# A change to a kernel

A Trainium2 kernel in Tile. Each change is traced through the code before it is run; then its result is given, and at the end why.

## The reference

~~~python
import jax, jax.numpy as jnp
from jax import lax
import numpy as np
D_MODEL = 2048
BATCH = 1
SEQ = 512
DEPTH = 1
DEC_BATCH = 8
DEC_SEQ = 1
PAST_LEN = 4096
PAGE_SIZE = 128
MIX_DIM = D_MODEL
CONV_DIM = MIX_DIM // 2
CONV_GROUPS = 16
CONV_WIDTH = 3
GLA_HEADS = 4
GLA_V_DIM = MIX_DIM - CONV_DIM
GLA_QK_DIM = GLA_V_DIM // 2
GLA_DK = GLA_QK_DIM // GLA_HEADS
GLA_DV = GLA_V_DIM // GLA_HEADS
GATE_RANK = 16
GATE_TAU = 16.0
GLA_CHUNK = 64
D_FF = 5632
EPS = 1e-6
_S1 = CONV_DIM
_S2 = _S1 + CONV_DIM
_S3 = _S2 + CONV_DIM
_S4 = _S3 + GLA_QK_DIM
_S5 = _S4 + GLA_QK_DIM
_S6 = _S5 + GLA_V_DIM
_S7 = _S6 + GLA_V_DIM
IN_COLS = _S7 + GATE_RANK
kernel_name = "hybrid_shortconv_gla_convffn_step"
def rmsnorm(x, g):
    xf = x.astype(jnp.float32)
    var = jnp.mean(xf * xf, axis=-1, keepdims=True)
    return (xf * lax.rsqrt(var + EPS) * g.astype(jnp.float32)).astype(x.dtype)
def causal_dwconv(u, prev, w):
    full = jnp.concatenate([prev.astype(u.dtype), u], axis=1)
    L = u.shape[1]
    y = full[:, 0:L] * w[0]
    for tap in range(1, CONV_WIDTH):
        y = y + full[:, tap:tap + L] * w[tap]
    return y, full[:, -(CONV_WIDTH - 1):]
def pick_chunk(L):
    return GLA_CHUNK if L % GLA_CHUNK == 0 else L
def gla_chunked(q, k, v, logf, s0, chunk):
    B, L, H, DK = q.shape
    DV = v.shape[-1]
    n = L // chunk
    def blocks(t):
        return jnp.moveaxis(t.reshape((B, n, chunk) + t.shape[2:]), 1, 0)
    mask = jnp.tril(jnp.ones((chunk, chunk), dtype=bool))[None, :, :, None, None]
    def step(S, inp):
        qc, kc, vc, gc = inp
        b = jnp.cumsum(gc, axis=1)
        inter = jnp.einsum('bihk,bhkv->bihv', qc * jnp.exp(b), S)
        diff = b[:, :, None] - b[:, None, :]
        decay = jnp.exp(jnp.where(mask, diff, -jnp.inf))
        A = jnp.einsum('bihk,bjhk,bijhk->bhij', qc, kc, decay)
        intra = jnp.einsum('bhij,bjhv->bihv', A, vc)
        bC = b[:, -1]
        kdec = kc * jnp.exp(bC[:, None] - b)
        S_new = jnp.exp(bC)[..., None] * S + jnp.einsum('bjhk,bjhv->bhkv', kdec, vc)
        return S_new, inter + intra
    s_fin, o = lax.scan(step, s0, (blocks(q), blocks(k), blocks(v), blocks(logf)))
    o = jnp.moveaxis(o, 0, 1).reshape(B, L, H, DV)
    return o, s_fin
def mixer(xn, conv_prev, gla_prev, w_in, conv_w, gate_w2, gate_b, gla_norm_g, w_out, chunk):
    Bn, L, _ = xn.shape
    proj = xn @ w_in
    bg, cg, hin, q, k, v, og, glr = jnp.split(proj, [_S1, _S2, _S3, _S4, _S5, _S6, _S7], axis=-1)
    cu, conv_new = causal_dwconv(cg * hin, conv_prev, conv_w)
    ya = bg * cu
    f32 = jnp.float32
    logf = jax.nn.log_sigmoid((glr @ gate_w2 + gate_b).astype(f32)) / GATE_TAU
    qh = q.astype(f32).reshape(Bn, L, GLA_HEADS, GLA_DK) * (GLA_DK ** -0.5)
    kh = k.astype(f32).reshape(Bn, L, GLA_HEADS, GLA_DK)
    vh = v.astype(f32).reshape(Bn, L, GLA_HEADS, GLA_DV)
    lf = logf.reshape(Bn, L, GLA_HEADS, GLA_DK)
    o, s_new = gla_chunked(qh, kh, vh, lf, gla_prev.astype(f32), chunk)
    var = jnp.mean(o * o, axis=-1, keepdims=True)
    o = o * lax.rsqrt(var + EPS) * gla_norm_g.astype(f32).reshape(GLA_HEADS, GLA_DV)
    yb = (o.reshape(Bn, L, GLA_V_DIM) * jax.nn.silu(og.astype(f32))).astype(xn.dtype)
    out = jnp.concatenate([ya, yb], axis=-1) @ w_out
    return out, conv_new, s_new
def conv_ffn(xn, prev, w_up, conv_w, conv_b, w_down):
    u, v = jnp.split(xn @ w_up, 2, axis=-1)
    cu, new = causal_dwconv(u, prev, conv_w)
    h = jax.nn.silu(cu + conv_b) * v
    return h @ w_down, new
def trunk(x, conv_prev, gla_prev, ffn_prev, norm_mix_g, w_in, conv_w, gate_w2, gate_b,
          gla_norm_g, w_out, norm_ffn_g, w_up, ffn_conv_w, ffn_conv_b, w_down, final_norm_g):
    chunk = pick_chunk(x.shape[1])
    convs, glas, ffns = [], [], []
    for l in range(DEPTH):
        m, c_new, s_new = mixer(rmsnorm(x, norm_mix_g[l]), conv_prev[l], gla_prev[l], w_in[l],
                                conv_w[l], gate_w2[l], gate_b[l], gla_norm_g[l], w_out[l], chunk)
        x = x + m
        f, f_new = conv_ffn(rmsnorm(x, norm_ffn_g[l]), ffn_prev[l], w_up[l], ffn_conv_w[l],
                            ffn_conv_b[l], w_down[l])
        x = x + f
        convs.append(c_new)
        glas.append(s_new)
        ffns.append(f_new)
    return rmsnorm(x, final_norm_g), jnp.stack(convs), jnp.stack(glas), jnp.stack(ffns)
def setup_inputs(seed: int = 0) -> dict:
    key = jax.random.key(seed)
    ks = jax.random.split(key, 20)
    nrm = jax.random.normal
    f32 = jnp.float32
    return {
        "x_prompt": nrm(ks[0], (BATCH, SEQ, D_MODEL), f32),
        "x_sample": nrm(ks[1], (DEC_BATCH, DEC_SEQ, D_MODEL), f32),
        "state_conv": nrm(ks[2], (DEPTH, DEC_BATCH, CONV_WIDTH - 1, CONV_DIM), f32),
        "state_gla": 0.5 * nrm(ks[3], (DEPTH, DEC_BATCH, GLA_HEADS, GLA_DK, GLA_DV), f32),
        "state_ffn_conv": nrm(ks[4], (DEPTH, DEC_BATCH, CONV_WIDTH - 1, D_FF), f32),
        "norm_mix_g": 1.0 + 0.02 * nrm(ks[5], (DEPTH, D_MODEL), f32),
        "w_in": nrm(ks[6], (DEPTH, D_MODEL, IN_COLS), f32) * D_MODEL ** -0.5,
        "conv_w": nrm(ks[7], (DEPTH, CONV_WIDTH, CONV_DIM), f32) * CONV_WIDTH ** -0.5,
        "gate_w2": nrm(ks[8], (DEPTH, GATE_RANK, GLA_QK_DIM), f32) * GATE_RANK ** -0.5,
        "gate_b": 0.1 * nrm(ks[9], (DEPTH, GLA_QK_DIM), f32),
        "gla_norm_g": 1.0 + 0.02 * nrm(ks[10], (DEPTH, GLA_V_DIM), f32),
        "w_out": nrm(ks[11], (DEPTH, MIX_DIM, D_MODEL), f32) * MIX_DIM ** -0.5,
        "norm_ffn_g": 1.0 + 0.02 * nrm(ks[12], (DEPTH, D_MODEL), f32),
        "w_up": nrm(ks[13], (DEPTH, D_MODEL, 2 * D_FF), f32) * D_MODEL ** -0.5,
        "ffn_conv_w": nrm(ks[14], (DEPTH, CONV_WIDTH, D_FF), f32) * CONV_WIDTH ** -0.5,
        "ffn_conv_b": 0.02 * nrm(ks[15], (DEPTH, D_FF), f32),
        "w_down": nrm(ks[16], (DEPTH, D_FF, D_MODEL), f32) * D_FF ** -0.5,
        "final_norm_g": 1.0 + 0.02 * nrm(ks[17], (D_MODEL,), f32),
    }
def reference(x_prompt, x_sample, state_conv, state_gla, state_ffn_conv, norm_mix_g, w_in,
              conv_w, gate_w2, gate_b, gla_norm_g, w_out, norm_ffn_g, w_up, ffn_conv_w,
              ffn_conv_b, w_down, final_norm_g):
    dt = x_prompt.dtype
    zero_conv = jnp.zeros((DEPTH, BATCH, CONV_WIDTH - 1, CONV_DIM), dt)
    zero_gla = jnp.zeros((DEPTH, BATCH, GLA_HEADS, GLA_DK, GLA_DV), jnp.float32)
    zero_ffn = jnp.zeros((DEPTH, BATCH, CONV_WIDTH - 1, D_FF), dt)
    y_prompt, conv_p, gla_p, ffn_p = trunk(
        x_prompt, zero_conv, zero_gla, zero_ffn, norm_mix_g, w_in, conv_w, gate_w2, gate_b,
        gla_norm_g, w_out, norm_ffn_g, w_up, ffn_conv_w, ffn_conv_b, w_down, final_norm_g)
    y_sample, conv_s, gla_s, ffn_s = trunk(
        x_sample, state_conv, state_gla, state_ffn_conv, norm_mix_g, w_in, conv_w, gate_w2,
        gate_b, gla_norm_g, w_out, norm_ffn_g, w_up, ffn_conv_w, ffn_conv_b, w_down, final_norm_g)
    return (y_prompt, y_sample, conv_p, gla_p, ffn_p, conv_s, gla_s, ffn_s)
_drawn_inputs = setup_inputs
def setup_inputs(seed=0):
    import zlib
    import numpy as np
    out = dict(_drawn_inputs(seed))
    spreads = {}
    factors = {'gla_norm_g': 8.0, 'norm_ffn_g': 2.92, 'ffn_conv_b': 6.702, 'final_norm_g': 2.827}
    for name, (base, spread) in spreads.items():
        noise = np.random.default_rng([zlib.crc32(name.encode()), seed]).standard_normal(out[name].shape)
        drawn = base * np.exp(spread * noise) if base else spread * noise
        out[name] = __import__('jax').numpy.asarray(drawn.astype(out[name].dtype))
    for name, factor in factors.items():
        out[name] = (out[name] * factor).astype(out[name].dtype)
    return out
~~~

## The kernel

This version passes the check below. Parts that the changes do not touch are left out, as marked.

~~~python
from collections import deque
from contextlib import ExitStack
import concourse.bass as bass
import concourse.tile as tile
from concourse import mybir
from concourse.masks import make_identity
from concourse._compat import with_exitstack
F32 = mybir.dt.float32
F32R = mybir.dt.float32r
U8 = mybir.dt.uint8
AF = mybir.ActivationFunctionType
ALU = mybir.AluOpType
PSUM = bass.MemoryType.PSUM
DRAM = bass.MemoryType.DRAM
P = 128
D = 2048
KD = D // P
NP = 512
NS = 8
T = NP + NS
HT = T // 2
# ... lines 22 to 24 left out
FF = 5632
NF = FF // P
# ... lines 27 to 38 left out
):
# ... lines 40 to 42 left out
    w_in, w_out, w_up, w_down = w_in[0], w_out[0], w_up[0], w_down[0]
    cp = ctx.enter_context(tc.tile_pool(name="consts", bufs=1))
    wp = ctx.enter_context(tc.tile_pool(name="weights", bufs=3))
    tp = ctx.enter_context(tc.tile_pool(name="tmp", bufs=8))
    dp = ctx.enter_context(tc.tile_pool(name="scratch", bufs=1, space=DRAM))
# ... lines 48 to 71 left out
    def tmp():
        return tp.tile([P, T + 2], F32, tag="t", name="t")
    def two(ap):
        return ap.rearrange("p (a b) -> p a b", a=2)
# ... lines 76 to 94 left out
    def split(src, hi, lo, scale=None):
        if scale is None:
            nc.scalar.activation(hi, src, AF.Copy)
            nc.vector.tensor_tensor(lo, src, hi.bitcast(F32), op=ALU.subtract)
        else:
            nc.scalar.activation(hi, src, AF.Copy, scale=scale)
            nc.vector.scalar_tensor_tensor(
                lo, src, scale, hi.bitcast(F32), op0=ALU.mult, op1=ALU.subtract
            )
    def halves(t):
        return t[:, :HT], t[:, HT:T]
    def mm3(outs, lhs, acts, first, last):
        wh, wl = lhs
        xh, xl = acts
# ... lines 109 to 115 stand in the diff
            return
        while queue:
            try:
                next(queue[0])
                return
            except StopIteration:
                queue.popleft()
    def drain():
        while soon or queue:
            tick()
    def new_mm():
        return [mmp.tile([P, 512], F32, tag="mm", name="mm") for _ in range(2)]
    def span(ps, w, acts, k0, pk0, nk, nkt):
        outs = [x[:, :HT] for x in ps]
        for k in range(k0, k0 + nk):
            mm3(outs, (w[0][:, k - pk0, :], w[1][:, k - pk0, :]), acts[k], k == 0, k == nkt - 1)
    def group(w, c0, acts):
        ps = new_mm()
        ws = [piece(w, k0, 8, c0, P) for k0 in (0, 8)]
# ... lines 135 to 140 stand in the diff
    ones = cp.tile([P, P], F32, name="ones")
    nc.vector.memset(ones, 1.0)
    eps_t = cp.tile([P, 1], F32, name="eps_t")
    nc.vector.memset(eps_t, EPS)
    actx = ctx.enter_context(ExitStack())
    bigA = actx.enter_context(tc.tile_pool(name="bigA", bufs=1, side="right"))
    bctx = ctx.enter_context(ExitStack())
    b12p = bctx.enter_context(tc.tile_pool(name="b12", bufs=1))
    def pair_tiles(pool, tag):
        return [pool.tile([P, T], F32R, tag=f"{tag[0]}{s}{tag[1:]}", name=tag[0] + s) for s in "hl"]
    xa, xw = [], {}
    for k in range(KD):
        if k < KD // 2:
            if k % 2 == 0:
                b11 = pair_tiles(bigA, f"b{k // 2}")
                b12 = pair_tiles(b12p, f"c{k // 2}")
            xa.append([(halves(x)[k % 2], halves(y)[k % 2]) for x, y in zip(b11, b12)])
        else:
            xw[0, k], xw[1, k] = pair_tiles(bigA, f"x{k}")
            xa.append([halves(xw[i, k]) for i in range(2)])
    xT_d = dp.tile([KD, P, T], F32, name="xT_d")
    x1_d = dp.tile([KD, P, T], F32, name="x1_d")
# ... lines 163 to 168 stand in the diff
    stc = cp.tile([P, 8, 16], F32, name="stc")
    stf = cp.tile([P, NF, 16], F32, name="stf")
    R = cp.tile([P, T], F32, name="R")
    glr = cp.tile([P, T], F32, tag="glr", name="glr")[:32, :]
    gmix, gffn, gb, gng, cw = (
        par[:, 0:16], par[:, 16:32], par[:, 32:36], par[:, 36:44], par[:, 44:68]
    )
    fcw, fcb = parf[:, 0 : 3 * NF], parf[:, 3 * NF : 4 * NF]
    def ptt(out, a, b, op):
        nc.gpsimd.tensor_tensor(out, a, b, op=op)
    def newton(r, v, t, eng):
        eng.tensor_tensor(t, r, r, op=ALU.mult)
        eng.tensor_tensor(t, t, v, op=ALU.mult)
        eng.tensor_scalar(t, t, -0.5, 1.5, op0=ALU.mult, op1=ALU.add)
        eng.tensor_tensor(r, r, t, op=ALU.mult)
    def rsqrt(src, n, v, r, t, eng):
        nc.scalar.activation(v, src, AF.Identity, scale=1.0 / n, bias=eps_t)
        nc.scalar.activation(r, v, AF.Ln)
        nc.scalar.activation(r, r, AF.Exp, scale=-0.5)
# ... lines 188 to 403 left out
    def bank():
# ... lines 405 to 408 left out
    def conv_tap(c, z, w, taps, j, bias=None):
        tap = w[:, 2 * taps + j : 2 * taps + j + 1]
# ... lines 411 to 414 left out
    def conv_rest(c, z, w, taps, j, st):
        tap = lambda i: w[:, i * taps + j : i * taps + j + 1]
        for i in (1, 0):
            nc.vector.scalar_tensor_tensor(
                c[:, :NP], z[:, i : i + NP], tap(i), c[:, :NP], op0=ALU.mult, op1=ALU.add
            )
            nc.vector.scalar_tensor_tensor(
                c[:, NP:T], st[:, i::2], tap(i), c[:, NP:T], op0=ALU.mult, op1=ALU.add
            )
# ... lines 424 to 442 left out
        nc.scalar.activation(out, out, AF.Exp, scale=-0.5)
# ... lines 444 to 446 left out
        for _ in rsqrt_rest(rsqrt_sums(src), n, out):
            pass
    zp = actx.enter_context(tc.tile_pool(name="zpads", bufs=1, side="right"))
    yt1 = actx.enter_context(tc.tile_pool(name="yt1", bufs=1, side="right"))
# ... lines 451 to 455 left out
    def next_z():
        zcount[0] += 1
        return zpad[zcount[0] % 2]
    def keep_last(z, j, n, new_p, new_s, get=None):
        jj = j % n
        if jj == 0:
            last[0] = zp.tile([P, 10, n], F32, tag=f"last{n}", name="last", bufs=2)
        if get:
            nc.scalar.activation(last[0][:, :, jj], z[:, NP:], AF.Copy)
        else:
            nc.gpsimd.tensor_copy(last[0][:, :, jj], z[:, NP:])
        if jj == n - 1:
            lt, c0 = last[0], (j - n + 1) * P
            def out():
                ps = (get or bank)()
                nc.tensor.transpose(
                    ps[: 10 * n, :P], lt.rearrange("p r j -> p (r j)"), idn
                )
                flat = zp.tile([110, P], F32, tag="flat", name="flat", bufs=2)
                nc.scalar.activation(flat[: 10 * n, :], ps[: 10 * n, :P], AF.Copy)
                for r in range(10):
                    dst = new_p[0, 0, r] if r < 2 else new_s[0, r - 2, 1]
                    (nc.gpsimd if get else nc.sync).dma_start(
                        dst[c0 : c0 + n * P].rearrange("(j p) -> j p", p=P),
                        flat[r * n : (r + 1) * n, :],
                    )
            soon.append(lambda: None)
            soon.append(out)
    def minus(out, ps, x):
        nc.vector.scalar_tensor_tensor(out, ps, -1.0, x, op0=ALU.mult, op1=ALU.subtract)
    def add(out, x, y):
        nc.vector.tensor_tensor(out, x, y, op=ALU.add)
    def sub(out, x, y):
        nc.vector.tensor_tensor(out, x, y, op=ALU.subtract)
# ... lines 490 to 492 left out
    slots = [None] * KD
    forms_d, xd = {"wo": g_d}, {}
    def load_form(kind, c, j):
        home = (7 * c + j) % 8
        parts_ = []
        for x in range(2):
            tiles = []
            for q in range(2):
                t = slots[2 * home + q].tile(
                    [P, T], F32R, tag=f"y{'hl'[x]}{2 * home + q}", name="form"
                )
                first = kind == "wo" or c == 0 and x == 1
                (nc.gpsimd if first else nc.sync).dma_start(
                    two(t.bitcast(F32)),
                    forms_d[kind][c][PLACE[ORDER[j]], x, 2 * q : 2 * q + 2].rearrange(
                        "i p c -> p i c"
                    ),
                )
                tiles += halves(t)
            parts_.append(tiles)
        xd[kind, c, ORDER[j]] = list(zip(*parts_))
    def stored(src, dst, hi):
        hi = hi[:, : src.shape[1]]
        split(src, hi.bitcast(F32R), src.bitcast(F32R))
        for d, x in zip(dst, (hi, src)):
            if len(d.shape) == 3:
# ... lines 519 to 524 stand in the diff
        sub(t1, b11, b12)
        minus(t2, t1, b22)
        sub(t3, b22, b12)
# ... lines 528 to 540 stand in the diff
        def mixed_done(k, y):
            if k % 2 == 0:
                return
            he, dst, i = even.pop(k - 1), g_d[k // 8], k // 2 % 4
            t21, t34 = pair_sums(he, y)
            for src, f in ((halves(he)[0], 6), (t21, 0), (t34, 2), (y, 4)):
                n = 1 if f == 6 else 2
                stored(src, [dst[f : f + n, x, i] for x in range(2)], tmp())
        def conv_tile(j):
            ps = group(w_in, 1024 + j * P, xa)
            cgr = tmp()
            evac(ps, cgr[:, :T])
            ps = group(w_in, 2048 + j * P, xa)
            hr = tmp()
            evac(ps, hr[:, :T])
            z = next_z()
            ptt(z[:, 2:], cgr[:, :T], hr[:, :T], ALU.mult)
            keep_last(z, j, 8, new_conv_p, new_conv_s)
            c = conv(z, cw, 8, j, stc[:, j, :])
            ps = group(w_in, j * P, xa)
            bgr, ya = tmp(), mixed(j)
            evac(ps, bgr[:, :T])
# ... lines 563 to 569 stand in the diff
            nc.gpsimd.memset(qm, 0.0)
            sel = gp.tile([P, NS], F32, name="sel")
            nc.gpsimd.memset(sel, 0.0)
            for j in range(4):
                nc.gpsimd.affine_select(
                    out=sel, in_=sel, compare_op=ALU.not_equal, fill=1.0,
                    base=-32 * j, pattern=[[-1, NS]], channel_multiplier=1,
                )
            w2s = gp.tile([32, 512], F32, name="w2s")
# ... lines 579 to 581 left out
            def v_rows(v, vt, d, c0, n):
                pb = bank()
# ... lines 584 to 598 left out
            def gla_head(h, q, k, vt):
# ... lines 600 to 780 left out
                sq, sq2, ro = tmp(), tmp(), tmp()
                nc.scalar.activation(sq[:, :T], o[:, 0, :], AF.Square)
                nc.scalar.activation(sq2[:, :T], o[:, 1, :], AF.Square)
                ptt(sq[:, :T], sq[:, :T], sq2[:, :T], ALU.add)
                yield
                rsqrt_wide(sq[:, :T], DV, ro[:, :T])
                yield
                yield
                for d in range(2):
                    nc.vector.scalar_tensor_tensor(
                        o[:, d, :], o[:, d, :], gng[:, 2 * h + d : 2 * h + d + 1], ro[:, :T],
                        op0=ALU.mult, op1=ALU.mult,
                    )
# ... lines 794 to 799 stand in the diff
                ps = group(w_in, 3072 + h * P, xa) if h else first[1]
                assert done[0] >= h - 1
                q = gp.tile([P, T], F32, tag="qk", name="q", bufs=5)
                for o, p, rr in zip(halves(q), ps, halves(R)):
                    nc.vector.scalar_tensor_tensor(
                        o, p[:, :HT], QSCALE, rr, op0=ALU.mult, op1=ALU.mult
                    )
                vt = gp.tile([P, 4, DV], F32, tag="vt", name="vt", bufs=2)
                v = []
                for d in range(2):
                    ps = group(w_in, 4096 + h * DV + d * P, xa)
                    t = gp.tile([P, T], F32, tag="v", name="v", bufs=2)
                    evac(ps, t)
                    v.append(t)
                    soon.append(lambda t=t, vt=vt, d=d: v_rows(t, vt, d, 0, 4))
                soon.append(lambda v=v, h=h: v_samples(v, h))
                queue.append(gla_head(h, q, k, vt))
# ... lines 817 to 829 stand in the diff
            evac(ps, og[:, :T])
# ... lines 831 to 857 stand in the diff
    def weights(source, dma7):
        raw, s = {}, wxp.tile([P, 1024], F32, tag="s", name="s", bufs=1)
        loads = []
        for m, k in ((1, 1), (2, 1), (2, 2), (1, 2)):
            w = (wp if m == 1 else wxr).tile(
                [P, 1024], F32, tag="raw", name="raw", bufs=m + 2
            )
            src = source(m, k)
            loads.append((w.rearrange("p (k c) -> p k c", k=src.shape[1]), src))
            raw[m, k] = w
        for x in loads[:3]:
            nc.sync.dma_start(*x)
        def plus(out, x, y):
            return lambda: nc.vector.tensor_tensor(out, x, y, op=ALU.add)
        def dma_plus(out, x):
            return lambda: nc.gpsimd.dma_start(out, x, accum_op=ALU.add)
        src = {
            1: raw[1, 1], 2: raw[1, 2], 3: s, 4: raw[2, 2], 5: s, 6: s, 7: raw[2, 1],
        }
        sums = {
            5: plus(s, raw[2, 2], raw[2, 1]), 6: plus(s, s, raw[1, 1]), 3: plus(s, s, raw[1, 2]),
        }
        if not dma7:
            sums[7] = plus(raw[2, 1], raw[2, 1], raw[1, 1])
        return dict(
# ... lines 883 to 898 stand in the diff
        def sum_next():
            if i + 1 < len(order):
                kind, at, r = order[i + 1]
                if r in state[kind, at]["sums"]:
                    state[kind, at]["sums"][r]()
        if i >= len(order):
            return
        in_place = i + 1 < len(order) and order[i + 1][2] == 6
        kind, at, r = order[i]
        src = state[kind, at]["src"][r]
        his[i] = wp.tile([P, 1024], F32R, tag="hi", name="hi")
        nc.scalar.activation(his[i], src, AF.Copy)
        if not in_place:
            sum_next()
        los[i] = wp.tile([P, 1024], F32R, tag="lo", name="lo")
        nc.vector.tensor_tensor(los[i], src, his[i].bitcast(F32), op=ALU.subtract)
# ... lines 915 to 921 stand in the diff
        kind, at, r = order[i]
        st = state[kind, at]
        b = BANK[r]
        if b not in st["bank"]:
            st["bank"][b] = mm_bank()[:, :HT]
        wh, wl = (x.rearrange("p (k c) -> p k c", k=8) for x in (his.pop(i), los.pop(i)))
        for k in range(8):
            xh, xl = xq[INPUT[r], k]
            for j, (w, x) in enumerate(((wh, xh), (wh, xl), (wl, xh))):
                nc.tensor.matmul(
                    st["bank"][b], w[:, k, :], x, start=b not in st["used"] and k == 0 and j == 0,
                    stop=k == 7 and j == 2, skip_group_check=True,
                )
        st["used"].add(b)
    def copied(st, b):
        st["bank"][b] = bank()[:, :HT]
        st["used"].add(b)
        nc.scalar.activation(st["bank"][b], st["bank"]["a"], AF.Copy)
    def up_finish(i):
        kind, (t,), r = order[i]
        st = state[kind, (t,)]
        bk = st["bank"]
# ... lines 944 to 948 left out
        elif r == 5:
            st["c"] = tmp()[:, :HT]
            nc.scalar.activation(st["c"], bk["c"], AF.Copy)
        elif r == 7:
            st["v"] = tmp()
            add(st["v"][:, HT:T], bk["a"], st["c"])
        elif r == 4:
            nc.scalar.activation(st["v"][:, :HT], bk["a"], AF.Copy)
        z1, z2 = st["z"][:, 2 : 2 + HT], st["z"][:, 2 + HT : 2 + T]
        if r == 2 and t < 2:
            nc.scalar.activation(z1, bk["e"], AF.Copy)
        elif r == 2:
            nc.vector.tensor_tensor(z1, bk["e"], R[:, :HT], op=ALU.mult)
        elif r == 3:
# ... lines 963 to 968 stand in the diff
        d = 0 if t else 5
        yield d
        x = z[:, 2 : 2 + T] if t < 2 else v[:, :T]
        nc.vector.tensor_tensor(x, x, R, op=ALU.mult)
        yield d + 0.5
        c = tmp()
        conv_tap(c, z, fcw, NF, t, fcb[:, t : t + 1])
        conv_rest(c, z, fcw, NF, t, stf[:, t, :])
        yield d + 1.5
        s = tmp()
        nc.scalar.activation(s[:, :T], c[:, :T], AF.Silu)
        keep_last(
            z, t, 11, new_ffn_p, new_ffn_s,
            lambda: seeded["f"][:, :512] if t == NF - 1 else mm_bank(),
        )
        if t < 2:
            yield d + 3
            nc.vector.tensor_tensor(v[:, :T], v[:, :T], R, op=ALU.mult)
        yield d + 3.5
        h = tmp()[:, :T]
        nc.vector.scalar_tensor_tensor(h, v[:, :T], -1.0, s[:, :T], op0=ALU.mult, op1=ALU.mult)
        if t >= NF - CH:
            yield d + 4.5
            stored(h, hl_d[t - NF + CH], fh())
            return
        if t % 2 == 0:
            even[t] = h
            return
        he, dst = even.pop(t - 1), f_d[t // 8]
        i = t // 2 % 4
        yield 7
        t21, t34 = pair_sums(he, h)
        yield 8.5
        stored(halves(he)[0], [dst[6, x, i] for x in range(2)], fh())
        yield 10.5
        stored(t21, [dst[0:2, x, i] for x in range(2)], fh())
        yield 11.5
        stored(t34, [dst[2:4, x, i] for x in range(2)], tmp())
        yield 14
        stored(h, [dst[4:6, x, i] for x in range(2)], fh())
    def fh():
        return wxp.tile([P, T], F32, tag="fh", name="fh")
    f_d = [dp.tile([7, 2, 4, P, HT], F32, name=f"f_d{c}") for c in range(NCD)]
    forms_d["down"] = f_d
    hl_d = [[dp.tile([P, T], F32, name=f"h{s}_d{t}") for s in "hl"] for t in range(CH)]
    even = {}
    def two_banks(name):
# ... lines 1016 to 1026 stand in the diff
    def load_residual(g):
        new_sums(g)
        for q in range(4):
            nc.gpsimd.dma_start(two(acc[g, q]), rows_of(xT_d, "wo", g, q))
    def add_residual(g):
        for q in range(4):
            nc.gpsimd.dma_start(
                two(acc[g, q]), rows_of(x1_d, "down", g, q), accum_op=ALU.add
            )
    def load_last():
        for i in range(CH):
            ts = pair_tiles(bigA, f"b{i}")
            for t, d in zip(ts, hl_d[i]):
# ... lines 1040 to 1045 left out
    def chunk_product(i):
        kind, (c, g), r = order[i]
        st = state[kind, (c, g)]
# ... lines 1049 to 1063 left out
    def chunk_finish(i):
        kind, (c, g), r = order[i]
        st = state[kind, (c, g)]
        bk = st["bank"]
        def onto(q, b, op=ALU.add):
            a = two(acc[g, q])
            if kind == "down" and c == 0 and (q, b) not in ((1, "f"), (3, "a")):
                scale = 1.0 if op == ALU.add else -1.0
                nc.scalar.activation(a, inner(bk[b]), AF.Copy, scale=scale)
            else:
                nc.vector.tensor_tensor(a, a, inner(bk[b]), op=op)
        if r in (1, 6):
            b = "e" if r == 1 else "f"
            bk[b] = seeded.pop(b) if b in seeded else two_banks(b)
            st["used"].add(b)
            nc.scalar.activation(inner(bk[b]), inner(bk["a"]), AF.Copy)
        if r == 6:
            onto(1, "c")
            onto(3, "c", ALU.subtract)
        elif r == 2:
            onto(0, "e")
        elif r == 7:
            onto(3, "a", ALU.subtract)
        elif r == 3:
# ... lines 1088 to 1108 stand in the diff
            a, m = acc[g, q], first_tile("wo", g, q // 2)
            kept = a
            if g == NG - 1 and q in (1, 2):
                kept = tmp()[:, :T]
                nc.scalar.activation(kept, a, AF.Copy)
            nc.sync.dma_start(rows_of(x1_d, "wo", g, q), two(kept))
            xg[q] = tmp()[:, :T]
            for j in range(2):
                nc.scalar.activation(
                    halves(xg[q])[j], halves(a)[j], AF.Copy, scale=gffn[:, m + j : m + j + 1]
# ... lines 1119 to 1126 left out
        def out(f, t):
            if f == 7 or g == NG - 1:
                split(t, *form(f, g))
            else:
                hi = tmp()[:, :T]
                split(t, hi.bitcast(F32R), t.bitcast(F32R))
                for d, x in zip((t_d[f - 4, g, 0], t_d[f - 4, g, 1]), (hi, t)):
                    nc.sync.dma_start(d, x)
# ... lines 1135 to 1144 left out
        t1, t2 = xg[0], tmp()[:, :T]
# ... lines 1146 to 1170 left out
    def norm_sums():
        pss = []
        for b in range(2):
            pss.append(bank())
            for j, x in enumerate(halves(ssq[b])):
                nc.tensor.matmul(pss[b][:, :HT], ones, x, start=j == 0, stop=j == 1)
        return pss
    def run_steps(now):
        for s in list(steps):
            while s and s[1] + s[2] <= now:
                s[2] = next(s[0], None)
                if s[2] is None:
                    steps.remove(s)
                    s = None
    def marked(ps, x):
# ... lines 1186 to 1197 stand in the diff
        if j == 0 and more:
            begin(n + 1)
# ... lines 1200 to 1226 stand in the diff
        prepare(i + 2)
        if j == 5 and more:
            state[groups[n + 1]]["seventh"]()
        run_steps(i + 0.5)
        tick()
        if i == NW + 7:
            factors = rsqrt_rest(norm_sums(), D, R)
        if i in (NW + 8, NW + 9):
            next(factors)
        if kind == "wo":
            c, g = at
            if c == 0 and g == 0 and j == 0:
                load_form("wo", 1, 0)
            if c == 0 and j == 4 and g + 1 < NG:
                load_residual(g + 1)
            if c == 0 and g == NG - 1 and j >= 1:
                load_form("wo", 1, j)
            if c == 1 and g == NG - 1:
                for f, h in {
                    1: ((5, 0), (5, 1)), 2: ((5, 2),), 3: ((4, 0), (4, 1)), 4: ((4, 2),),
# ... lines 1247 to 1263 stand in the diff
                if g == NG - 1 and j >= 1:
                    load_form("down", c + 1, j)
            elif g == 1 and j == 1:
                load_last()
        in_order()
    chunk_finish(len(order) - 1)
    in_order()
    assert not steps and not even
    pctx.close()
    mmp = pctx.enter_context(tc.tile_pool(name="mm", bufs=4, space=PSUM))
    msp = pctx.enter_context(tc.tile_pool(name="misc", bufs=4, space=PSUM))
    yctx.close()
    fp = ctx.enter_context(tc.tile_pool(name="fin", bufs=1, side="right"))
# ... lines 1277 to 1285 left out
    def half(b, tiles):
        t0, n = PARTS[b]
        fin = fp.tile([P, len(tiles), D], F32, name=f"y{b}")
        sums = fp.tile([P, 3, 4], F32, tag="sums", name="sums", bufs=2)
# ... lines 1290 to 1332 left out
        def finish():
# ... lines 1334 to 1339 left out
            for b in range(4):
                for i, (u0, un) in enumerate(tiles):
# ... lines 1342 to 1346 left out
                    dst = y_sample[:, 0, :] if u0 == NP else y_prompt[0, u0 : u0 + un, :]
# ... lines 1348 to 1385 left out
~~~

## The check

Each version is built for the chip and then run in the instruction-level simulator with its race detector on. The run must end, and the outputs must be finite and agree with the reference within bounds. A version can fail by a data race, a semaphore race, a deadlock, NaN or inf, wrong values, a read of memory that it has not written, or a refusal by the build. The simulator fills memory that was never written with NaN and refuses most reads of bytes that still belong to an earlier tile. Tile gives a tile its slot at its first write; tiles of one tag take their slots in the order in which the code first writes them, while other ready work may be reordered; a deadlock over slots is found when the kernel is built. The race detector takes semaphore waits and drains, with what follows from them, as order. Queue order serves between TensorE's matmuls and transposes, except in the row-tile case below; on another engine it does not order a compute instruction's write after an earlier compute instruction's read, whatever the distance. It also counts as data races, when nothing orders them, two engines on one PSUM bank and 32-partition quadrant, reads included; two matmuls from different row tiles of one tiling mode into one bank and quadrant; and two Pool instructions in which different Q7 cores both read or both write the same 16 partitions, the cores being counted from each operand's start partition. A wait on an engine's compute instruction covers its earlier compute instructions. Most reads of SBUF or PSUM bytes last written under another tensor's name are refused, padding included.

## Change 1, to the kernel above

~~~diff
--- before.py
+++ after.py
@@ -109,7 +109,7 @@
         for i, (w, x) in enumerate(((wh, xh), (wh, xl), (wl, xh))):
             for o, xx in zip(outs, x):
                 nc.tensor.matmul(o, w, xx, start=first and i == 0, stop=last and i == 2)
-    soon, queue = deque(), deque()
+    soon, queue, extra = deque(), deque(), deque()
     def tick():
         if soon:
             soon.popleft()()
@@ -135,6 +135,8 @@
         for k0 in range(0, KD, 4):
             span(ps, ws[k0 // 8], acts, k0, k0 // 8 * 8, 4, KD)
             tick()
+        if extra and next(extra[0], extra) is extra:
+            extra.popleft()
         return ps
     idn = cp.tile([P, P], F32, name="idn")
     make_identity(nc, idn)
@@ -163,6 +165,7 @@
     o_d = dp.tile([NH * 2, P, T], F32, name="o_d")
     g_d = [dp.tile([7, 2, 4, P, HT], F32, name=f"g_d{c}") for c in range(2)]
     t_d = dp.tile([3, 4, 2, P, T], F32, name="t_d")
+    mt_d = dp.tile([4, 4, 2, P, T], F32, name="mt_d")
     v_d = dp.tile([NH, NS, DV], F32, name="v_d")
     par = cp.tile([P, 68], F32, name="par")
     parf = cp.tile([P, 176], F32, name="parf")
@@ -519,6 +522,56 @@
                 x = two(x)
                 d = d.rearrange("f p c -> p f c")
             nc.gpsimd.dma_start(d, x)
+    def acc_tag(n):
+        return f"x{'hl'[n % 2]}{8 + n // 2}"
+    xq = {}
+    def form(f, g):
+        if f == 1:
+            x = pair_tiles(bigA, f"b{g}")
+        elif f in (2, 3):
+            x = [
+                bigA.tile([P, T], F32R, tag=acc_tag(4 * g + q), name="b2")
+                for q in ((0, 3) if f == 2 else (1, 2))
+            ]
+        else:
+            k = {5: 0, 4: 4, 6: 8, 7: 12}[f] + g
+            x = [slots[k].tile([P, T], F32R, tag=f"y{s}{k}", name=f"y{s}{k}") for s in "hl"]
+        for j, q in enumerate(zip(*(halves(y) for y in x))):
+            xq[f, 2 * g + j] = q
+        return x
+    def first_tile(kind, g, m):
+        return 4 * g + 2 * m if kind == "down" else 2 * g + 8 * m
+    def rows_of(d, kind, g, q):
+        m, b = first_tile(kind, g, q // 2), q % 2
+        return d[m : m + 2, :, b * HT : (b + 1) * HT].rearrange("m p c -> p m c")
+    def mixer_sums(g):
+        xg = [tmp()[:, :T] for _ in range(4)]
+        for q, x in enumerate(xg):
+            m = first_tile("mix", g, q // 2)
+            nc.gpsimd.dma_start(two(x), rows_of(xT_d, "mix", g, q))
+            for j, h in enumerate(halves(x)):
+                nc.scalar.activation(h, h, AF.Copy, scale=gmix[:, m + j : m + j + 1])
+        def out(f, t):
+            if g == 0:
+                split(t, *form(f, g))
+            else:
+                stored(t, [mt_d[f - 4, g, x] for x in range(2)], tmp())
+        yield
+        t1, t2 = xg[0], tmp()[:, :T]
+        sub(t1, xg[0], xg[1])
+        minus(t2, t1, xg[3])
+        out(5, t1)
+        yield
+        minus(xg[2], t2, xg[2])
+        out(4, t2)
+        out(7, xg[2])
+        yield
+        sub(xg[1], xg[3], xg[1])
+        out(6, xg[1])
+    def load_mixer_sums(g):
+        for f in (5, 4, 7, 6):
+            for x, t in enumerate(form(f, g)):
+                nc.gpsimd.dma_start(t.bitcast(F32), mt_d[f - 4, g, x])
     def pair_sums(he, h):
         t21, t34 = tmp()[:, :T], tmp()[:, :T]
         (b11, b12), (b21, b22), (t2, t1), (t3, t4) = map(halves, (he, h, t21, t34))
@@ -528,13 +581,13 @@
         minus(t4, t2, b21)
         return t21, t34
     with ExitStack() as mix:
-        slots[:4] = [yt1] * 4
-        even = {}
+        slots[0::4] = [yt1] * 4
+        even, evp = {}, [None]
         def mixed(k):
             if k % 2:
                 return tmp()[:, :T]
             if k < KD // 2:
-                even[k] = yt1.tile([P, T], F32, tag="yl3", name="ye")
+                even[k] = evp[0].tile([P, T], F32, tag="ye", name="ye")
             else:
                 even[k] = zpad[0][:, 2 : 2 + T]
             return even[k]
@@ -563,7 +616,7 @@
             nc.vector.tensor_tensor(ya, bgr[:, :T], c[:, :T], op=ALU.mult)
             mixed_done(j, ya)
         with ExitStack() as gl:
-            gp = gl.enter_context(tc.tile_pool(name="gla", bufs=1))
+            gp = evp[0] = gl.enter_context(tc.tile_pool(name="gla", bufs=1))
             at = gp.tile([P, 4, P], F32, name="at")
             nc.gpsimd.memset(at, 0.0)
             qm = gp.tile([P, NS, 32], F32, name="qm")
@@ -794,6 +847,8 @@
                     nc.sync.dma_start(o_d[2 * h + d], o[:, d, :])
                 done[0] += 1
             for h in range(NH):
+                if h == 1:
+                    extra.extend(mixer_sums(g) for g in range(4))
                 ps = group(w_in, 3584 + h * P, xa) if h else first[0]
                 k = gp.tile([P, T], F32, tag="qk", name="k", bufs=5)
                 evac(ps, k)
@@ -817,13 +872,15 @@
                 if h:
                     conv_tile(h - 1)
             conv_tile(NH - 1)
-            assert not queue, len(queue)
+            assert not queue and not extra, (len(queue), len(extra))
         yctx = ctx.enter_context(ExitStack())
-        slots[4:14] = [yctx.enter_context(tc.tile_pool(name="yt2", bufs=1, side="right"))] * 10
+        yt2 = yctx.enter_context(tc.tile_pool(name="yt2", bufs=1, side="right"))
+        slots[1::4] = slots[2::4] = [yt2] * 4
         wxr = yctx.enter_context(tc.tile_pool(name="raw2", bufs=4, side="right"))
-        for j in range(4, 8):
-            conv_tile(j)
-        for j in range(8):
+        wxp = yctx.enter_context(tc.tile_pool(name="sums", bufs=2, side="right"))
+        for g in (1, 2):
+            load_mixer_sums(g)
+        for j in range(2):
             og, e, on = tmp(), mixed(8 + j), tmp()
             nc.sync.dma_start(on[:, :T], o_d[j])
             ps = group(w_in, 5120 + j * P, xa)
@@ -831,27 +888,34 @@
             nc.scalar.activation(e, og[:, :T], AF.Silu)
             nc.vector.tensor_tensor(e, e, on[:, :T], op=ALU.mult)
             mixed_done(8 + j, e)
-            if 2 <= j < 6:
-                for x in range(2 * j - 4, min(2 * j - 2, 7)):
-                    load_form("wo", 0, x)
     bctx.close()
-    wx = ctx.enter_context(ExitStack())
-    wxp = wx.enter_context(tc.tile_pool(name="sums", bufs=2))
-    slots[14:] = [yctx.enter_context(tc.tile_pool(name="yt3", bufs=1, side="right"))] * 2
+    slots[3::4] = [yctx.enter_context(tc.tile_pool(name="yt3", bufs=1))] * 4
+    load_mixer_sums(3)
+    for k in range(8):
+        for f, kk, b in ((1, k, 0), (2, k + 8, 0), (3, k + 8, 1)):
+            xq[f, k] = [xa[kk][x][b] for x in range(2)]
     for dst, src in ((new_conv_s, state_conv), (new_ffn_s, state_ffn_conv)):
         nc.gpsimd.dma_start(dst[0, :, 0, :], src[0, :, 1, :])
     NG = KD // 4
     def up_source(t, m, k):
         c0 = (m - 1) * FF + t * P
         return w_up[(k - 1) * 1024 : k * 1024, c0 : c0 + P].rearrange("(k p) c -> p k c", p=P)
-    def first_tile(kind, g, m):
-        return 2 * g + 8 * m if kind == "wo" else 4 * g + 2 * m
     def chunk_source(kind, w, c, g, m, k):
         c0 = first_tile(kind, g, m - 1) * P
         return w[8 * c * P : 8 * (c + 1) * P, c0 : c0 + 2 * P].rearrange(
             "(i t p) c -> t p i c", t=2, p=P
         )[k - 1]
+    MIX = (
+        ("ch", 4), ("ch", 5), ("b", 4), ("og", 2), ("ch", 6), ("ch", 7), ("b", 6), ("og", 4),
+        ("og", 6),
+    )
+    def mix_source(n, m, k):
+        what, j = MIX[n]
+        c0 = {"ch": 1024 * m + j * P, "b": (j + m - 1) * P, "og": 5120 + (j + m - 1) * P}[what]
+        return w_in[(k - 1) * 1024 : k * 1024, c0 : c0 + P].rearrange("(k p) c -> p k c", p=P)
     def source(kind, at):
+        if kind == "mix":
+            return lambda m, k: mix_source(*at, m, k)
         if kind == "up":
             return lambda m, k: up_source(*at, m, k)
         return lambda m, k: chunk_source(kind, w_out if kind == "wo" else w_down, *at, m, k)
@@ -883,16 +947,20 @@
             src=src, sums=sums, bank={}, used=set(), rest=loads[3],
             seventh=dma_plus(raw[2, 1], raw[1, 1]) if dma7 else lambda: None,
         )
-    groups = [("wo", (c, g)) for c in range(2) for g in range(NG)]
+    groups = [("mix", (n,)) for n in range(len(MIX))]
+    groups += [("wo", (c, g)) for c in range(2) for g in range(NG)]
     groups += [("up", (t,)) for t in range(NF)]
     groups += [("down", (c, g)) for c in range(NCD) for g in range(NG)]
     order = [(*x, r) for x in groups for r in ORDER]
-    NW = 7 * 2 * NG
+    NM = 7 * len(MIX)
+    NW = NM + 7 * 2 * NG
     NU = NW + 7 * NF
     state, his, los = {}, {}, {}
     def begin(n):
         kind, at = groups[n]
-        state[kind, at] = weights(source(kind, at), kind == "up" or at[0] > 0)
+        state[kind, at] = weights(
+            source(kind, at), kind == "up" or kind in ("mix", "wo") and at[0] > 0
+        )
     def load_rest(n):
         nc.sync.dma_start(*state[groups[n]]["rest"])
     def prepare(i):
@@ -915,7 +983,6 @@
         if in_place:
             sum_next()
     BANK = {1: "a", 6: "a", 7: "a", 4: "a", 5: "c", 2: "e", 3: "f"}
-    xq = {}
     def mm_bank():
         return mmp.tile([P, 512], F32, tag="mm", name="mm")
     def up_product(i):
@@ -963,6 +1030,93 @@
             add(z2, bk["f"], st["c"])
             if t >= 2:
                 nc.vector.tensor_tensor(z2, z2, R[:, HT:], op=ALU.mult)
+    R2 = cp.tile([P, T], F32, tag="glr", name="R2")
+    conv_z = {}
+    def mult(out, x, y):
+        nc.vector.tensor_tensor(out, x, y, op=ALU.mult)
+    def mix_finish(i):
+        kind, (n,), r = order[i]
+        st = state[kind, (n,)]
+        bk = st["bank"]
+        what, j = MIX[n]
+        if r == 1:
+            copied(st, "e")
+        elif r == 6:
+            copied(st, "f")
+        elif r == 5:
+            st["c"] = tmp()[:, :HT]
+            nc.scalar.activation(st["c"], bk["c"], AF.Copy)
+        elif r in (2, 7):
+            st[r] = tmp()[:, :T]
+        if r in (2, 3):
+            u = halves(st[2])
+            f = halves(conv_z[j] if what == "b" else R)
+            if r == 3:
+                add(u[1], bk["f"], st["c"])
+                if what != "ch":
+                    mult(u[1], u[1], f[1])
+            elif what == "ch":
+                nc.scalar.activation(u[0], bk["e"], AF.Copy)
+            else:
+                mult(u[0], bk["e"], f[0])
+        elif r in (7, 4):
+            v = halves(st[7])
+            if r == 7:
+                add(v[1], bk["a"], st["c"])
+            if what == "b":
+                f = halves(conv_z[j + 1])
+                if r == 7:
+                    mult(v[1], v[1], f[1])
+                else:
+                    mult(v[0], bk["a"], f[0])
+            elif r == 4:
+                nc.scalar.activation(v[0], bk["a"], AF.Copy)
+    def mix_gate(n):
+        st = state.pop(("mix", (n,)))
+        u, v = st[2], st[7]
+        what, j = MIX[n]
+        if what == "ch":
+            zt = next_z()
+            z = zt[:, 2 : 2 + T]
+            nc.vector.scalar_tensor_tensor(z, u, -1.0, v, op0=ALU.mult, op1=ALU.mult)
+            mult(z, z, R2)
+            yield 1.5
+            c = tmp()
+            tap = cw[:, 16 + j : 17 + j]
+            nc.scalar.activation(c[:, :T], z, AF.Copy, scale=tap)
+            keep_last(zt, j, 8, new_conv_p, new_conv_s, mm_bank)
+            yield 3.5
+            conv_rest(c, zt, cw, 8, j, stc[:, j, :])
+            yield 4.5
+            nc.vector.scalar_tensor_tensor(
+                z, c[:, :T], 1.0 if j % 2 == 0 else -1.0, R, op0=ALU.mult, op1=ALU.mult
+            )
+            conv_z[j] = z
+            return
+        k = j
+        if what == "og":
+            k = 8 + j
+            mult(v, v, R)
+            on = [tmp()[:, :T] for _ in range(2)]
+            for x in range(2):
+                nc.sync.dma_start(on[x], o_d[j + x])
+            yield 0.5
+            nc.scalar.activation(u, u, AF.Silu)
+            nc.scalar.activation(v, v, AF.Silu, scale=-1.0)
+            yield 3
+            mult(u, u, on[0])
+            mult(v, v, on[1])
+            yield 4
+        dst, i = g_d[k // 8], k // 2 % 4
+        t21, t34 = pair_sums(u, v)
+        yield 4.5
+        stored(halves(u)[0], [dst[6:7, x, i] for x in range(2)], fh())
+        yield 7
+        stored(v, [dst[4:6, x, i] for x in range(2)], fh())
+        yield 7.5
+        stored(t21, [dst[0:2, x, i] for x in range(2)], fh())
+        yield 10.5
+        stored(t34, [dst[2:4, x, i] for x in range(2)], fh())
     def gate(t):
         st = state.pop(("up", (t,)))
         z, v = st["z"], st["v"]
@@ -1016,11 +1170,6 @@
         return dnp[0].tile([P, 1024], F32, tag=name, name=name)
     def inner(ps):
         return ps.rearrange("p (m c) -> p m c", m=2)[:, :, :HT]
-    def acc_tag(n):
-        return f"x{'hl'[n % 2]}{8 + n // 2}"
-    def rows_of(d, kind, g, q):
-        m, b = first_tile(kind, g, q // 2), q % 2
-        return d[m : m + 2, :, b * HT : (b + 1) * HT].rearrange("m p c -> p m c")
     def new_sums(g):
         for q in range(4):
             acc[g, q] = bigA.tile([P, T], F32, tag=acc_tag(4 * g + q), name="acc")
@@ -1088,21 +1237,7 @@
             onto(1, "f")
         elif r == 4:
             onto(2, "a", ALU.subtract)
-    ssq = [cp.tile([P, T], F32, tag="glr", name="ssq"), R]
-    def form(f, g):
-        if f == 1:
-            x = pair_tiles(bigA, f"b{g}")
-        elif f in (2, 3):
-            x = [
-                bigA.tile([P, T], F32R, tag=acc_tag(4 * g + q), name="b2")
-                for q in ((0, 3) if f == 2 else (1, 2))
-            ]
-        else:
-            k = {5: 0, 4: 4, 6: 8, 7: 12}[f] + g
-            x = [slots[k].tile([P, T], F32R, tag=f"y{s}{k}", name=f"y{s}{k}") for s in "hl"]
-        for j, q in enumerate(zip(*(halves(y) for y in x))):
-            xq[f, 2 * g + j] = q
-        return x
+    ssq = []
     def projected(g):
         xg = {}
         def ready(q):
@@ -1186,12 +1321,13 @@
         for m in range(2):
             nc.tensor.matmul(inner(ps)[:, m, :], x[:, :P], x, start=True, stop=True)
     in_order = InOrder(nc.gpsimd.engine, nc.sync.engine)
+    mult(R2, R, R)
     begin(0)
     load_rest(0)
-    load_residual(0)
     prepare(0)
     prepare(1)
     steps, seeded = [], {}
+    finish = {"mix": mix_finish, "wo": chunk_finish, "up": up_finish, "down": chunk_finish}
     for i, (kind, at, r) in enumerate(order):
         j, n = i % 7, i // 7
         more = n + 1 < len(groups)
@@ -1200,27 +1336,30 @@
         if j == 2 and more:
             load_rest(n + 1)
         if i:
-            (up_finish if order[i - 1][0] == "up" else chunk_finish)(i - 1)
-        if i in (0, NW, NU):
+            finish[order[i - 1][0]](i - 1)
+        if i in (NM, NW, NU):
             pctx.close()
-        if i in (0, NU):
+        if i in (NM, NU):
             dnp[0] = pctx.enter_context(tc.tile_pool(name="down", bufs=1, space=PSUM))
             seeded = {b: two_banks(b) for b in "ef"}
         elif i == NW:
             mmp = pctx.enter_context(tc.tile_pool(name="mm", bufs=4, space=PSUM))
             msp = pctx.enter_context(tc.tile_pool(name="misc", bufs=4, space=PSUM))
-        (up_product if kind == "up" else chunk_product)(i)
+        (up_product if kind in ("mix", "up") else chunk_product)(i)
         if j == 0:
-            if n and groups[n - 1][0] == "up":
-                steps.append([gate(groups[n - 1][1][0]), i, 0])
+            if n and groups[n - 1][0] in ("mix", "up"):
+                before, (t,) = groups[n - 1]
+                steps.append([(gate if before == "up" else mix_gate)(t), i, 0])
             if kind == "wo" and at[0] == 1:
+                if not ssq:
+                    ssq += [cp.tile([P, T], F32, tag="glr", name="ssq"), R]
                 steps.append([projected(at[1]), i, 0])
         run_steps(i)
-        if i in (0, NU):
+        if i in (NM, NU):
             marked(seeded["e"], xd[kind, 0, 1][0][0])
-        if i in (2, NU + 2):
+        if i in (NM + 2, NU + 2):
             marked(seeded["f"], xd[kind, 0, 1][0][0])
-        if i == NW:
+        if i in (0, NW):
             x = xq[1, 0][0]
             for ps in [bank() for _ in range(4)]:
                 nc.tensor.matmul(ps[:, :HT], x[:, :P], x, start=True, stop=True)
@@ -1247,17 +1386,19 @@
                     5: ((6, 0), (6, 1)), 6: ((6, 2),),
                 }.get(j, ()):
                     load_sum(f, h)
-        if kind == "up" and at[0] == NF - 1:
+        if 7 * n in (NM - 7, NU - 7):
             for x in {1: (0, 1), 2: (2, 3), 4: (4, 5), 6: (6,)}.get(j, ()):
-                load_form("down", 0, x)
+                load_form(groups[n + 1][0], 0, x)
+        if i == NM - 1:
+            load_residual(0)
         if kind == "down":
             c, g = at
             if c == 0 and g == 0 and j == 1:
                 drain()
             if c == 0 and j == 0:
                 new_sums(g)
-            if c == 1 and j == 5:
-                add_residual((g + 2) % NG)
+            if j == 5 and (c, g) in ((1, 0), (1, 1), (1, 2), (2, 2)):
+                add_residual({0: 2, 1: 3}.get(g, c - 1))
             if c + 1 < NCD:
                 if g == 1 and j == 1:
                     load_form("down", c + 1, 0)
~~~

### Trace

1. Hunks, in order.
 - `extra` is a deque stepped at the end of `group`.
 - `mt_d` is DRAM scratch `[4,4,2,P,T]`.
 - `xq`, `form`, `rows_of`, `first_tile` and `acc_tag` move up; `mixer_sums` and `load_mixer_sums` are new.
 - `slots` are regrouped by residue mod 4; the even tile moves from `yt1` tag `yl3` to `gp` tag `ye`.
 - `extra` is filled at `h == 1`.
 - `conv_tile` 4..7, output gates 2..7 and the early `load_form("wo", 0, x)` leave the first part; `wxp` moves right and `yt3` left.
 - Nine `mix` groups come first in `order`; `NM` is new; the `begin` flag changes.
 - `mix_finish`, `mix_gate`, `R2` and `conv_z` are new.
 - `ssq` is made late, PSUM pools switch at `NM`, and wo chunk 0 forms load in the last group before `NM`.
 - `add_residual` is rescheduled.

2. `extra`. Each generator has three yields and a return, so it takes 4 calls of `group`; four generators take 16. From `h == 1` there are 7 calls (k, q, two v, three in `conv_tile`) for h = 1, 2, 3, plus 3 for `conv_tile(NH - 1)`: 24. The assert `not extra` holds.

3. `mixer_sums`: does an in-place low part spoil a later sum? For g > 0 `stored` writes the low part over its source. `minus(t2, t1, xg[3])` precedes `out(5, t1)`, `minus(xg[2], t2, xg[2])` precedes `out(4, t2)`, and form 6 uses only `xg[1]` and `xg[3]`. `first_tile("mix", g, m)` is `2 * g + 8 * m`, so g = 3, m = 1 gives tiles 14 and 15, matching `xq[f, 2 * g + j]`. It closes. Live tiles of tag `t` reach about six (four loads, `t2`, one high part) beside the convolution and GLA tiles in 8 slots; the GLA lines are left out, so the peak cannot be formed.

4. Slots. Forms 5, 4, 6, 7 take slots 0+g, 4+g, 8+g, 12+g: g = 0 is `yt1`, g = 1 and 2 `yt2`, g = 3 `yt3`. `yt3` holds 4 × 2 × 2080 = 16640 bytes, the same as `b12`, whose pool `bctx.close()` has just ended. On the right, 8 slots of 4160 plus `sums` (4096 + 2 × 2080 = 8256) is 41536, against 12 × 4160 = 49920 before. It fits. `gp` grows by one tile of 2080; its total is left out. Only the line creating `wx` and the next, which opens `wxp` from it, are seen to name it, and both are removed, so no printed use of it is left.

5. `xq` for forms 1, 2, 3: `xa[k][x][0]` is the `b11` half and `xa[kk][x][b]` the halves of x8..x15. Every key (1..7, 0..7) is set before `up_product(0)`.

6. Order of products. `ORDER` is left out. The marks at `NM` and `NM + 2` put 1 at place 0 and 6 at place 2; `in_place` puts 5 just before 6. The branches of `chunk_finish` suggest (1, 5, 6, 2, 7, 3, 4), with 7 fifth. Is `conv_z[5]` set when group 2 (`b`, 4) asks for it? Group 1's gate starts at i = 14 and sets it at 18.5; the finish of product 7 is at i = 19. With that order it is set.

7. Signs in `mix_gate`. `v` carries minus the second tile. `ch`: `z = -u * v`, then times `R2`. Odd `conv_z` carries -1, which cancels it for `b`. `og`: Silu with `scale=-1.0`. All agree with the reference. `zpad` alternates: ch4 takes [1], ch5 [0], ch6 [1], ch7 [0]; b4 is finished by i = 21, before ch6's gate at i = 35.

8. PSUM bits. `copied` seeds a `bank()` by ScalarE and then accumulates; the Trainium skill's PSUM page says such a write does not set `has_written`. The four matmuls at `if i in (0, NW):` touch four misc banks over `:HT` first, and the state flush goes to `mm_bank`. This closes.

9. wo chunk 0 loads, in group 8 (i = 56..62). b6 is group 7, its gate starts at i = 49, and it stores place 6 at 53.5, 4:6 at 56, 0:2 at 56.5 and 2:4 at 59.5. Loads at j = 1, 2, 4, 6 are i = 57, 58, 60, 62. `pair_sums` names its halves (t2, t1) and (t3, t4), so forms 1 and 5 need 53.5 and 56.5, forms 6 and 2 need 56.5 and 56, and forms 7, 3, 4 need 59.5 and 56. All are written first.

10. wo chunk 1 loads. `MIX[8]` is `("og", 6)`: k = 14, `dst, i = g_d[k // 8], k // 2 % 4` gives `g_d[1]`, i = 3. `NM` is 63. Its gate is appended at i = 63, `j == 0`, as `steps.append([(gate if before == "up" else mix_gate)(t), i, 0])`. By its yields, `u` gets Silu at 63.5, the multiply at 66, `pair_sums` at 67, and the first store, `stored(halves(u)[0], [dst[6:7, x, i] ...` at 67.5; then 70, 70.5 and 73.5.

11. Which read of `g_d[1]` comes first? The retained lines are `if c == 0 and g == 0 and j == 0:` and `load_form("wo", 1, 0)`. At i = 63 `at` is (0, 0) and j is 0, so they run in that same trip. `home` is 7, and the DMAs read `forms_d[kind][c][PLACE[ORDER[j]], x, 2 * q : 2 * q + 2]` for q = 0, 1, that is all four i, i = 3 included.

12. Can another writer or a dependency save it? `run_steps(63)` and `run_steps(63.5)` carry the gate only through its Silu. In the first part only k = 0..3 (`conv_tile`) and k = 8, 9 reach `mixed_done`; `og` 2 and 4 write i = 1 and 2. So `g_d[1][..., 3]` has no write ahead of this load, whatever `PLACE` says, because every place of i = 3 is stored at 67.5 or later. Dependencies come from accesses in the order written, so the later store is ordered behind this read, not before it. Before the change all of `g_d` was stored before the loop, so the line was then safe. The og4 slice (i = 2, place 6) is stored at 60.5 and is not at fault.

13. The rest. Other chunk 1 forms load at c = 0, g = 3, j >= 1, i >= 85, after 73.5. `ssq` takes tag `glr` after `R2`'s last use. The `begin` flag turns `dma7` off for down, where `sums[7]` then does the same sum on VectorE.

14. Weighing. The read in step 11 happens on every schedule: 128 partitions of the i = 3 slice, high and low parts, come from DRAM scratch that nothing has written. The slot pressure of step 3 is only possible. Forecast: a read of never-written memory, whose NaN would otherwise reach the wo chunk 1 products.

Verdict before the run: it reads memory that it has not written, or goes out of bounds (chance of passing: 5 in 100).

### Result

The version produced NaN or inf.

~~~text
NonfiniteError: g_d1_120 has 33280 nan elements, 50%
~~~

## Trying a fix

Steps 10 to 12 found this. The 33280 elements are 128 × 260, slice i = 3 of `g_d[1]`, and 50% because the q = 1 load takes i = 2 and 3 (66560). The repair must issue this load after the store at 73.5; moving one condition does that.

~~~diff
--- before.py
+++ after.py
@@ -1375,5 +1375,5 @@
         if kind == "wo":
             c, g = at
-            if c == 0 and g == 0 and j == 0:
+            if c == 0 and g == 2 and j == 0:
                 load_form("wo", 1, 0)
             if c == 0 and j == 4 and g + 1 < NG:
~~~

The load now stands at i = 63 + 14 = 77, behind all four stores of the last gate, and before its first product at i = 91. Home 7 means slots 14 and 15, which wo chunk 0, with homes 0 to 6, leaves alone; the mixer products that read them end at i = 62. No tile is added. What remains is a fault that the NaN hid, such as one in the rescheduled `add_residual`. Chance of passing: 80 in 100.

The patched version passed the check.

The pass confirms that the load at i = 77, behind the stores ending at 73.5, removes the NaN, and no second fault showed in the check; the patched version was not run on a chip. The patch cures the fault and keeps the whole change. It gives up half of the prefetch distance, 14 trips in place of 28 before i = 91. `g == 1 and j == 3`, trip 73, would also stand behind `run_steps(i + 0.5)`. The try asked for too much when it said that the load must come after the store at 73.5. The load reads one place of each slice. The i = 2 half was whole at trip 63, when its places 2 and 3, stored at 66.5, were not yet written, so the place read is not one of those, and the store at 73.5 writes only those two. The first form is the `b11` half, which is stored at place 6, so the store at 67.5 is the one it needs; `PLACE` is left out, so that last point is inferred.

## Why change 1 failed

The deciding rule is Tile's, not a printed line's: accesses to the same bytes keep the order in which the code writes them, so a store written after a load cannot feed it. In the kernel before the change the same load was safe because every `mixed_done` call preceded the loop. A chip would be harmed too (not run): the load would take whatever that scratch held.

The trace in hindsight. The forecast was right in cause. It named a read of never-written memory, and the checker reported it as NaN in the DMA's source.

Step 9 has one slip: "b6 is group 7". Counted from 0, as elsewhere there, `("b", 6)` is group 6; its gate start of 49 is right.

The patched version, which differs from the failing one only in this condition, settles the tag `t` pressure of step 3 and the `gp` growth of step 4 for the build. Step 6 rested on an `ORDER` inferred from printed branches, and steps 3 and 4 met left-out lines.

To carry over. When producers of a DRAM scratch move into a software-pipelined loop, compare the trip of each retained prefetch with the trip of the last delayed store to every slice it reads.
